# A change to a kernel

A Trainium2 kernel in raw Bass. Each change is traced through the code before it is run; then its result is given, and at the end why.

## The inputs

From the reference program:

~~~python
D_MODEL = 2048
BATCH = 1
SEQ = 256
DEPTH = 2
CHUNK = 64
Q_BLOCK = 128
HA = 8
A_NOPE = 128
A_ROPE = 64
A_V = 128
Q_RANK = 384
KV_RANK = 128
ROPE_THETA = 10000.0
HB = 4
B_DH = 64
HC = 4
C_DH = 128
LEFT_CHUNKS = 8
REL_CLIP = 256
REL_SIZE = REL_CLIP + CHUNK
MIX_WIDTH = HA * A_V + HB * 2 * B_DH + HC * C_DH
IN_SIZES = (Q_RANK, KV_RANK, A_ROPE,
            HB * 2 * B_DH, HB * 2 * B_DH, HB * 2 * B_DH,
            HC * C_DH, HC * C_DH, HC * C_DH)
IN_WIDTH = sum(IN_SIZES)
D_FF = 4 * D_MODEL
EPS = 1e-6
NEG = -1e30
DEPTH_2 = 1
N_META = 16
HEAD_DIM = 64
ATTN_WIDTH = D_MODEL // 2
N_HEADS = ATTN_WIDTH // HEAD_DIM
N_KV_HEADS = N_HEADS // 4
KV_GROUP = N_HEADS // N_KV_HEADS
KV_WIDTH = N_KV_HEADS * HEAD_DIM
SSM_WIDTH = D_MODEL - ATTN_WIDTH
SSM_GROUP_CH = 16
SSM_GROUPS = SSM_WIDTH // SSM_GROUP_CH
SSM_STATE = 64
WINDOW = 128
BLOCK = 128
PAD = BLOCK - N_META
D_FF_2 = 4 * D_MODEL
IN_WIDTH_2 = ATTN_WIDTH + 2 * KV_WIDTH + SSM_WIDTH
NORM_EPS = 1e-6
def setup_inputs(seed=0):
    out = dict(first_inputs(seed))
    for name, value in second_inputs(seed + 1).items():
        if name != "x":
            out[name + "_2"] = value
    return out
def setup_inputs(seed=0):
    import zlib
    import numpy as np
    out = dict(_drawn_inputs(seed))
    spreads = {}
    factors = {'attn_norm': 3.108,
     'q_a_norm': 8.0,
     'kv_a_norm': 8.0,
     'lambda_q2': 5.735,
     'diff_subln': 4.989,
     'rel_bias': 6.687,
     'ssm_lambda_re_2': 200.0,
     'ssm_lambda_im_2': 38.464,
     'ssm_log_step_2': 41.728,
     'ssm_b_re_2': 52.624,
     'ssm_b_im_2': 53.128,
     'ssm_c_re_2': 54.672,
     'ssm_c_im_2': 53.616}
    for name, (base, spread) in spreads.items():
        noise = np.random.default_rng([zlib.crc32(name.encode()), seed]).standard_normal(out[name].shape)
        drawn = base * np.exp(spread * noise) if base else spread * noise
        out[name] = __import__('jax').numpy.asarray(drawn.astype(out[name].dtype))
    for name, factor in factors.items():
        out[name] = (out[name] * factor).astype(out[name].dtype)
    return out
~~~

## The kernel

This version passes the check below. Parts that the changes do not touch are left out, as marked.

~~~python
from contextlib import ExitStack
import numpy as np
import concourse.bass as bass
from concourse import mybir
F32 = mybir.dt.float32
F32R = mybir.dt.float32r
ALU = mybir.AluOpType
ACT = mybir.ActivationFunctionType
AX_X = mybir.AxisListType.X
RADD = bass.bass_isa.ReduceOp.add
P = 128
D = 2048
KT = D // P
S = 256
META = 16
# ... lines 16 to 49 left out
C_IN = 15
C_MLA = 3
C_O = 8
C_UP = 8
FCH = 4
C_FFN = FCH * 2 * C_UP
C_LAYER = C_IN + C_MLA + C_O + C_FFN
R_LAYER = C_LAYER - C_MLA
C_IN2, C_GLU, C_O2 = 10, 2, 8
C_ALL = DEPTH * C_LAYER + C_IN2 + C_GLU + C_O2 + C_FFN
CW = 256
CE = KT * CW
W = 512
NC = D // W
# ... lines 64 to 90 left out
def build(nc, stream, params, tables, tables2, cbias, xrow, gfin, metaT, smat, out, stabs, urow, yrow):
# ... lines 92 to 100 left out
    raw = [place(f"raw{i}", [P, KT, CW]) for i in range(2)]
    hi = [place(f"w_hi{i}", [P, KT, P], F32R) for i in range(2)]
# ... lines 103 to 106 left out
    xg_hi, xg_lo = xg[:, 0], xg[:, 1]
# ... lines 108 to 114 left out
    ones = place("ones", [P, P])
# ... lines 116 to 132 left out
    def par_at(name, i=0, n=1):
        return par[:, bass.ds(COLS[name] + i, n)]
# ... lines 135 to 137 left out
    ident = table("ident")
# ... lines 139 to 259 left out
    with ExitStack() as ctx:
        bank = [ctx.enter_context(nc.psum_tensor(f"bank{i}", [P, 512], F32)) for i in range(8)]
        def sem(name):
            return ctx.enter_context(nc.semaphore(name))
        par_landed = sem("par_landed")
        ident_landed = sem("ident_landed")
# ... lines 266 to 272 stand in the diff
        evac_done = sem("evac_done")
        low_out = sem("low_out")
        folded = sem("folded")
        const_ready = sem("const_ready")
        lam_chain = sem("lam_chain")
        lam_sum = sem("lam_sum")
        lam_exp = sem("lam_exp")
        xhi_ready = sem("xhi_ready")
        xlo_ready = sem("xlo_ready")
        sq_ready = sem("sq_ready")
        xt_done = sem("xt_done")
# ... lines 284 to 410 left out
        TILES_LAYER = 2 * R_LAYER
# ... lines 412 to 417 left out
        C2_LAYER = C_LAYER // 2
# ... lines 419 to 429 left out
        SSM_HALVES = {5: (0,), 6: (1,), 7: (2,), 8: (3,), 9: (4,), 10: (5,), 11: (6, 7), 12: (8,), 13: (9,), 14: (10, 11),
                      15: (12,), 16: (13,), 17: (14, 15)}
        SSM_SPLITS = {7: 0, 9: 1, 11: 2, 12: 3, 14: 4, 15: 5, 17: 6, 18: 7}
        SSM_ADDED = {9: 0, 12: 1, 15: 2, 18: 3}
        SSM_SUMS = 6
# ... lines 435 to 440 stand in the diff
        END = -1
        def gated_tiles(t):
            return [4 * (t // 2) + 2 * e + t % 2 for e in range(2)]
        def evacuated(T):
            return T + 6
        def pair_free(T, c):
            return evacuated(T - 3) if c == 0 else evacuated(T - 5)
        def bank_free(T, t):
            return evacuated(T - t - (5 if t < 2 else 1))
        def multiplied(T):
            return T + 3
        def lo_count(T, half):
            return 2 * T + half + 9
        def chunk_landed(c2):
# ... lines 455 to 472 stand in the diff
                    for i in range(2):
                        load_behind(l * R_LAYER + 2 * q + i, l * C_LAYER + 2 * q + i + 2, i)
                load_behind(l * R_LAYER + C_IN - 1, l * C_LAYER + C_IN + 1, 0)
                sp.wait_ge(uq_done, 14 * l + RAW0_FREE)
                load(l * C_LAYER + 18, 0)
                sp.wait_ge(uq_done, 14 * l + RAW0_FREE + 1)
                sp.dma_start(unread[:], stream[l * C_LAYER + 17][:, CE - 32:]).then_inc(landed[1], 16)
                sp.wait_ge(uq_done, 14 * l + RAW1_FREE)
                load(l * C_LAYER + 19, 1)
                c0, R0 = l * C_LAYER + 20, l * R_LAYER + C_IN
                def pair(n, between=None):
                    load_behind(R0 + n, c0 + n, 0)
                    if between is not None:
                        between()
                    load_behind(R0 + n + 1, c0 + n + 1, 1)
                def load_matrices(i):
                    sp.dma_start(sbc[:], smat[i]).then_inc(smat_landed, 16)
                def first_matrices():
                    sp.wait_ge(olo_ready, OTHERS * l + OTHERS)
                    sp.wait_ge(onlo_ready, HB * l + HB)
                    load_matrices(4 * l)
                def store_tables(i):
                    sp.wait_ge(tabs_out, i + 1)
                    sp.dma_start(stabs[i][:, 0:TAB_F], tabs[:]).then_inc(tabs_stored, 16)
                    sp.dma_start(stabs[i][:, TAB_F:TAB_ALL].rearrange("p (e j n) -> p e j n", e=2, j=PT),
# ... lines 498 to 501 left out
                with sp.Fori(0, 5) as q:
                    pair(6 + 2 * q)
                with sp.Fori(0, FCH - 1) as f:
                    def tables_and_matrices():
                        store_tables(4 * l + f)
                        load_matrices(4 * l + f + 1)
                    pair(16 + 16 * f, tables_and_matrices)
                    with sp.Fori(0, 7) as q:
                        pair(18 + 16 * f + 2 * q)
# ... lines 511 to 516 stand in the diff
            def load_drive(i):
                sp.dma_start(drv[i % 2][:].rearrange("p e j n -> p (e j n)"), stabs[i][:, TAB_E:TAB_TRIG]).then_inc(drv_landed[i % 2], 16)
            def load_trig(i):
# ... lines 520 to 526 stand in the diff
            load_drive(0)
            load_trig(0)
            load_drive(1)
            load_trig(1)
            chunk(2)
            load_readout(0)
            sp.wait_ge(u_landed[0], 16)
            load_trig(2)
            load_readout(1)
            sp.wait_ge(u_landed[1], 16)
            for s in range(1, 12):
                if 0 <= s - 2 and s < T2:
                    sp.wait_ge(bu_done, s - 1)
                    load_drive(s)
                if s % 2 == 1 and s < 10:
                    chunk((s + 1) // 2 + 2)
                if 0 <= s - 3 and s < T2:
                    sp.wait_ge(state_ready, s - 2)
                    load_trig(s)
                if 0 <= s - 4 and s - 2 < T2:
                    sp.wait_ge(y_done, s - 3)
                    load_readout(s - 2)
            with sp.Fori(0, (C_ALL - B2 - 8) // 2) as q:
                for i in range(2):
                    load_behind(R2 + 6 + 2 * q + i, B2 + 8 + 2 * q + i, i)
            T_LAST = T_FFN2 + 2 * T_UP * FCH - T_UP
            for c in range(NC):
                for m in range(2):
                    sp.wait_ge(evac_done, evacuated(T_LAST + 4 * c + 2 * m + 1))
                    sp.dma_start(out[:, m, W * c:W * c + W], x[:, m, W * c:W * c + W]).then_inc(stored, 16)
            sp.wait_ge(stored, 32 * NC)
        @block.tensor
        def _(pe):
            pe.sem_inc(tile_done, 2)
            def mm(o, a, b, start, stop):
                return pe.matmul(o, a, b, start=start, stop=stop, skip_group_check=True)
            def row_with_meta(b, j, k):
                mm(bank[b][:, 0:L2], hi[j][:, k, :], xg[:, 0, k, :], k == 0, False)
                mm(bank[b][:, 0:L2], hi[j][:, k, :], xg[:, 1, k, :], False, False)
                return mm(bank[b][:, 0:L2], lo[j][:, k, :], xg[:, 0, k, :], False, k == KT - 1)
            def paired_row(b, j, k):
                o = bank[b][:, 0:2 * S].rearrange("p (e n) -> p e n", e=2)
                mm(o, hi[j][:, k, :], xg[:, :, k, META:], k == 0, False)
                return mm(bank[b][:, 0:S], lo[j][:, k, :], xg[:, 0, k, META:], False, k == KT - 1)
            def tile(T, b, j, before=None, free=None, row=paired_row, counts=1):
                pe.wait_ge(evac_done, evacuated(T - 4) if free is None else free)
                for h in range(2):
                    pe.wait_ge(lo_ready, lo_count(T, h))
                    for k in range(8 * h, 8 * h + 8):
                        if before is not None:
                            before(k)
                        last = row(b, j, k)
                last.then_inc(tile_done, counts)
            wide_hi, wide_lo = ([v[j][:].rearrange("p k n -> p (k n)").rearrange("p (k n) -> p k n", n=W) for j in range(2)]
                                for v in (hi, lo))
            def last_wide(T, c, k0):
                for m in range(2):
                    for i in range(4):
                        if m == 0 and i % 2 == 0:
                            pe.wait_ge(lo_ready, lo_count(T, i // 2))
                        k = (k0 + 12 + i) % KT
# ... lines 588 to 593 left out
            def wide(T, c, t, k0, before=None):
                if t == 0:
                    pe.wait_ge(evac_done, pair_free(T, c))
                for i in range(4):
                    if i % 2 == 0:
                        pe.wait_ge(lo_ready, lo_count(T, i // 2))
                    k = (k0 + 4 * t + i) % KT
# ... lines 601 to 609 left out
            def wide_values(T, t, free):
                def row(i, m):
                    k = 4 * t + i
                    x_hi, x_lo = (xg[:, e, k, META + P * m:META + P * m + P] for e in range(2))
                    mm(bank[m][:], x_hi, wide_hi[t % 2][:, i, :], k == 0, False)
                    mm(bank[m][:], x_hi, wide_lo[t % 2][:, i, :], False, False)
                    return mm(bank[m][:], x_lo, wide_hi[t % 2][:, i, :], False, k == KT - 1)
                pe.wait_ge(lo_ready, lo_count(T, 0))
                for m in range(2):
                    if t == 0:
                        pe.wait_ge(evac_done, free[m])
                    for i in range(2):
                        row(i, m)
                pe.wait_ge(lo_ready, lo_count(T, 1))
# ... lines 624 to 627 left out
            def out_half(T, t, h, b, k0):
                pe.wait_ge(lo_ready, lo_count(T, h))
                for i in (2 * h, 2 * h + 1):
                    k = k0 + 4 * t + i
                    for m in range(2):
                        o = bank[b + m][:]
                        a_hi, a_lo = (v[:, k, P * m:P * m + P] for v in (act_hi, act_lo))
                        mm(o, a_hi, wide_hi[t][:, i, :], t == 0 and i == 0, False)
                        mm(o, a_hi, wide_lo[t][:, i, :], False, False)
# ... lines 637 to 648 stand in the diff
                    if k == 4 and turn is not None:
                        pe.wait_ge(evac_done, turn)
                        turn_x(n, NC - 1)
                    if k % 4 == 0 or k > 12:
                        pe.wait_ge(xlo_ready, KT * n + (k + 4 if k < 12 else k + 1))
                return wait
            def spread(i):
                pe.wait_ge(xlo_ready, 2 * KT * i + KT)
                pe.wait_ge(diag_ready, i + 1)
                mm(bank[4][:, 0:S], ones[:], diag[:].rearrange("p m n -> p (m n)"), True, True).then_inc(spread_done, 1)
            def widened(Tb, k0, n=None, before=None, tables=None):
                for c in range(NC):
                    for t in range(4):
# ... lines 662 to 665 left out
                        if n is not None and c and t == 0:
                            if c == 1 and tables is not None:
                                pe.wait_ge(tabs_out, tables)
                            pe.wait_ge(evac_done, evacuated(Tb + 4 * c - 1))
                            turn_x(n, c - 1)
            def ups(Tb, n=None):
                for t in range(4):
                    tile(Tb + t, t, t % 2, residual_ready(n, evacuated(Tb - 1)) if n is not None and t == 0 else None,
# ... lines 674 to 677 left out
            def ssm_tables(i):
                pe.wait_ge(mats_ready, i + 1)
                for e in range(2):
                    for j in range(PT):
                        pe.transpose(bank[4 + e][:, P * j:P * j + P], gmat[:, e, j, :], ident)
# ... lines 683 to 687 left out
            def ffn(T0, H0, n, n_next=None, i0=None):
# ... lines 689 to 698 left out
                    ups(T0 + 2 * T_UP * f)
                    if i0 is not None:
                        ssm_tables(i0 + f)
                    widened(T0 + 2 * T_UP * f + T_UP, 0, None, hidden_ready(f))
                ups(T0 + 2 * T_UP * (FCH - 1))
# ... lines 704 to 717 stand in the diff
                for t in range(4):
                    wide_values(T0 + VB + t, t, (evacuated(T0 + 8), evacuated(T0 + 9)))
                for t in range(2):
                    tile(T0 + QC + t, 2 + t, t, None, evacuated(T0 + 11))
                flat = [raw[i][:].rearrange("p k n -> p (k n)") for i in range(2)]
# ... lines 723 to 725 left out
                def fill(p, between=None):
                    i = FILL_ORDER[p]
                    if p < 2:
                        pe.wait_ge(evac_done, evacuated(T0 + (VC + 3, T_O - 1)[p]))
                    else:
                        pe.wait_ge(uq_out, 14 * l + p - 1)
                    if p == 0:
                        pe.wait_ge(const_ready, 1)
                        pe.wait_ge(tab_landed, 16)
                        pe.wait_ge(cn_ready, l + 1)
                        pe.wait_ge(landed[0], chunk_landed(l * C2_LAYER + 8))
                    if p == RAW0_FREE:
                        pe.wait_ge(landed[1], chunk_landed(l * C2_LAYER + 7))
                    if i < 10:
                        for n in (2 * i, 2 * i + 1):
# ... lines 741 to 743 left out
                            for k, w in enumerate(ws):
# ... lines 745 to 751 left out
                def sums(h):
                    pe.wait_ge(osq_ready, HB * l + h + 1)
                    mm(bank[2 + h % 2][:, 256:512], ones[:], osq[:, h, :], True, True).then_inc(oss_done, 1)
                def scores(u):
# ... lines 756 to 771 left out
                    for i, (q, k) in enumerate(parts):
                        mm(s[:, 0:128], q[:, 0:128], k[:, 0:128], i == 0, i == len(parts) - 1)
                    for i, (q, k) in enumerate(parts):
# ... lines 775 to 824 left out
                for m in range(2, UNITS - MLA0 + 3):
                    unit_step(MLA0 + m, MLA0, UNITS)
                    for w in OUT_HALVES.get(m, ()):
# ... lines 828 to 832 left out
                        elif w % 4 == 0:
                            pe.wait_ge(evac_done, evacuated(T0 + T_O + w // 2 - 1))
                        out_half(T0 + T_O + w // 2, w // 2 % 2, w % 2, 2, 8)
                pe.wait_ge(pt_ready, GROUPS * l + GROUPS)
                for c in range(NC):
                    if c % 2:
                        pe.wait_ge(evac_done, evacuated(T0 + T_O + 8 + 2 * c - 3))
                    for t in range(2):
# ... lines 841 to 844 left out
                        if c and t == 0:
                            pe.wait_ge(evac_done, evacuated(T0 + T_O + 8 + 2 * c - 1))
# ... lines 847 to 858 left out
            def read_out(i):
# ... lines 860 to 863 left out
                else:
                    pe.wait_ge(evac_done, evacuated(T_B2))
# ... lines 866 to 880 left out
            for s in range(SLOTS):
# ... lines 882 to 894 left out
                if s in VT2:
                    a = VT2.index(s)
                    pe.wait_ge(kstd_ready, 2)
                    pe.wait_ge(evac_done, evacuated(T_B2 + V0 + a))
# ... lines 899 to 902 left out
                    pe.transpose(bank[3][0:META, 256:384], v2[:, a, 256:L2], ident).then_inc(v2t_done, 1)
                if s in KSW:
# ... lines 905 to 910 left out
                    mm(bank[3][64:128, 0:L2], ident[:, 0:64], k2_own[:, a, 0, :], True, True).then_inc(ks_done, 1)
# ... lines 912 to 932 left out
            def values2(h):
                pe.wait_ge(pt2_ready, h + 1)
                if h % 2 == 0:
                    pe.wait_ge(alo_ready, h // 2 - 1) if h >= 4 else pe.wait_ge(evac_done, evacuated(T_GLU - 1))
# ... lines 937 to 943 left out
                mm(o[:, S - META:S], vm2[:, c:c + 64], w[:, 0:16], False, True).then_inc(pv2_done, 1)
            def gate_half(t, e):
                T = T_GLU + t
                if e == 0:
# ... lines 948 to 952 left out
                    else:
                        pe.wait_ge(evac_done, evacuated(T - 2))
                    pe.wait_ge(lo_ready, lo_count(T, 1))
# ... lines 956 to 968 left out
            for s in range(-2, H2 + 3):
# ... lines 970 to 975 left out
                for n, g in enumerate(GATE_HALVES.get(s, ())):
# ... lines 977 to 979 left out
                for w in SSM_HALVES.get(s, ()):
                    if w == 0:
                        pe.wait_ge(slo_ready, 4)
                        pe.wait_ge(evac_done, evacuated(T_O2 - 1))
                    elif w == 2:
                        pe.wait_ge(slo_ready, T2)
                    elif w % 4 == 0:
                        pe.wait_ge(evac_done, evacuated(T_O2 + w // 2 - 1))
# ... lines 988 to 994 left out
            for c in range(NC):
                if c % 2:
                    pe.wait_ge(evac_done, evacuated(T_O2 + T2 + 2 * c - 3))
                for t in range(2):
# ... lines 999 to 1002 left out
                    if c and t == 0:
                        pe.wait_ge(evac_done, evacuated(T_O2 + T2 + 2 * c - 1))
                        turn_x(5, c - 1)
# ... lines 1006 to 1012 left out
        def _(act):
            act.dma_start(ident, tables[:, 0:P]).then_inc(ident_landed, 16)
            act.dma_start(par[:], params).then_inc(par_landed, 16)
            def split(T, c2, r, j, more=0):
                if j == 0:
                    act.wait_ge(landed[r], chunk_landed(c2))
                act.wait_ge(tile_done, T + 1)
                for h in range(2):
                    act.activation(hi[j][:, 8 * h:8 * h + 8, :], raw[r][:, 8 * h:8 * h + 8, P * j:P * j + P], ACT.Copy)\
                        .then_inc(hi_ready, 1 + more * h)
            flat_hi, flat_raw = ([v[j][:].rearrange("p k n -> p (k n)") for j in range(2)] for v in (hi, raw))
            def split_wide(T, c2, r, j):
                if j == 0:
                    act.wait_ge(landed[r], chunk_landed(c2))
                act.wait_ge(tile_done, T + 1)
# ... lines 1028 to 1037 stand in the diff
                        act.wait_ge(sq_ready, 2 * NC * n + 2 * c + m - 1)
                    act.activation(sqj[m][:], x[:, m, W * c:W * c + W], ACT.Square, accum_out=ss[:, m, c:c + 1]).then_inc(sq_ready, 1)
            def squared_final(l, c):
                for m in range(2):
                    act.wait_ge(xgf_ready, 2 * NC * l + 2 * c + m + 1)
                    act.activation(xgf[m][:], xgf[m][:], ACT.Square, accum_out=ssf[:, m, c:c + 1]).then_inc(sqf_ready, 1)
            def root(n):
                act.wait_ge(ss_ready, n + 1)
                act.activation(std, st, ACT.Sqrt, bias=eps, scale=1.0 / D).then_inc(std_ready, 1)
            def low_to(T, b, dst, counts=1):
                act.wait_ge(tile_done, multiplied(T))
                act.activation(dst, bank[b][:, S:2 * S], ACT.Copy).then_inc(low_out, counts)
            def up(T0, c2, f, q, t, H0, to_wide=False):
# ... lines 1051 to 1055 left out
                else:
                    split(T + 2, c2 + C_UP * f + q + (t // 2 + 1) // 2, (1 + t // 2) % 2, t % 2)
                act.wait_ge(evac_done, evacuated(T))
                act.activation(act_hi[:, bass.ds(4 * q + t, 1), :], hid[t][:].rearrange("p (a n) -> p a n", a=1), ACT.Copy)\
# ... lines 1060 to 1066 left out
            def widened(Tb, c2, each=None, then=split):
# ... lines 1068 to 1078 left out
            def ssm_trig_table(i):
                act.wait_ge(phase4_ready, i + 1)
                act.activation(turn_n[:], phase[:], ACT.Abs).then_inc(abs4_ready, 1)
                act.activation(sin4, phase[:], ACT.Sin, scale=TWO_PI)
                act.wait_ge(abs4_ready, i + 1)
                act.activation(cos4, turn_n[:], ACT.Sin, scale=-TWO_PI, bias=half_pi).then_inc(ssm_trig, 1)
            def ssm_tables_out(i):
                act.wait_ge(mats_built, i + 1)
                for e in range(2):
                    act.activation(tab_e[:, e, :], bank[4 + e][:], ACT.Copy)
                act.wait_ge(feed_added, i + 1)
                built = bank[6][:].rearrange("p (j n) -> p j n", j=PT)
                for q in range(STRIDE):
                    r = slice(32 * q, 32 * q + 32)
                    last = act.activation(tab_t[r, :, 32 * q:P], built[r, :, 0:P - 32 * q], ACT.Copy)
                last.then_inc(tabs_out, 1)
            def ffn(T0, c2, H0, each=None, i0=None):
# ... lines 1096 to 1103 left out
                    ssm_trig_table(i0 + FCH - 1)
                ups(T0, c2, FCH - 1, H0)
                if i0 is not None:
                    ssm_tables_out(i0 + FCH - 1)
                widened(T0 + T_FFN_LAST, c2 + C_UP * (FCH - 1) + C_UP // 2, each, None if each is None else split)
# ... lines 1109 to 1128 stand in the diff
            with act.Fori(0, DEPTH) as l:
                T0, c0 = l * TILES_LAYER, l * C2_LAYER
                root(2 * l)
                def project(j, b, counts=1):
                    low_to(T0 + j, b, proj[:, bass.ds(j, 1), :].rearrange("p a n -> p (a n)"), counts)
                for c in range(3):
                    for j in range(2):
                        project(2 * c + j, (2 * c + j) % 4)
                        split(T0 + 2 * c + j + 2, c0 + (c + 1) // 2, (c + 1) % 2, j)
                act.wait_ge(evac_done, evacuated(T0 + QT))
                act.activation(csq[:], proj[:, 0:4, :], ACT.Square).then_inc(csq_ready, 1)
                for j in range(2):
                    project(6 + j, 2 + j)
                    split(T0 + 8 + j, c0 + 2, 0, j)
                act.wait_ge(cssb_ready, l + 1)
                for i, n in enumerate((Q_RANK, KV_RANK)):
                    act.activation(cstd[:, i, :], cssb[:, i, :], ACT.Sqrt, bias=eps, scale=1.0 / n).then_inc(cstd_ready, 1)
                for j in range(2):
                    project(8 + j, j)
                    split(T0 + 10 + j, c0 + 2, 1, j)
                act.activation(dl[:], par_at("log_step", 0, PAIRS), ACT.Exp).then_inc(ssm_exp, 1)
                for q in range(2):
                    for t in range(10 + 4 * q, 14 + 4 * q):
                        if not VB <= t < VB + 4:
                            project(t, 2 + t % 2, 5 if t == VB - 1 else 1)
                        (split_wide if VB <= t + 2 < VB + 4 else split)(T0 + t + 2, c0 + (t + 2) // 4, t // 2 % 2 ^ 1, t % 2)
                    if q == 0:
                        act.wait_ge(ssm_chain, CHAIN * l + 4)
                        act.activation(mag[:], dr[:], ACT.Exp)
                        act.activation(mag4[:], dr[:], ACT.Exp, scale=float(STRIDE)).then_inc(ssm_exp, 1)
                    else:
# ... lines 1160 to 1163 left out
                        act.activation(cs[:], ab0[:], ACT.Sin, scale=-1.0, bias=half_pi).then_inc(ssm_exp, 1)
                dst = [rq[:, 0], rq[:, 1]] + [qn[:, 2 * i:2 * i + 2, :] for i in range(4)] + [kn[:, 2 * i:2 * i + 2, :] for i in range(4)]
                dst = [d.rearrange("p a n -> p (a n)") for d in dst] + [va[:, g // 2, 512 * (g % 2):512 * (g % 2) + 512] for g in range(4)]
                def fill_out(p):
                    act.wait_ge(uq_done, 14 * l + p + 1)
                    act.activation(dst[FILL_ORDER[p]], bank[(p + 1) % 2][:], ACT.Copy).then_inc(uq_out, 1)
                def sums_out(h):
                    act.wait_ge(oss_done, HB * l + h + 1)
                    act.activation(ostd[:, h, :], bank[2 + h % 2][:, 256:512], ACT.Copy).then_inc(ostd_ready, 1)
                def out_split(i):
                    split_wide(T0 + T_O + i, c0 + 9 + i // 4, i // 2 % 2, i % 2)
                def exps(u):
# ... lines 1176 to 1178 left out
                    for i, r in enumerate((slice(0, 128), slice(128, 384))):
# ... lines 1180 to 1182 left out
                def weights_out(g):
# ... lines 1184 to 1186 left out
                    act.activation(probT[g % 2][:], bank[6 + g % 2][:, 0:384], ACT.Copy).then_inc(pt_ready, 1)
                def output(g):
                    act.wait_ge(pv_done, GROUPS * l + g + 1)
                    o = bank[g % 2 if g >= 8 else 2 + g % 2][:, 0:256]
                    if g < HB:
                        act.activation(ob[:, g, :], o, ACT.Copy).then_inc(ob_ready, 1)
                        act.activation(osq[:, g, :], o, ACT.Square).then_inc(osq_ready, 1)
                    else:
                        act.activation(act_hi[:, mixed_tile(g), :], o, ACT.Copy).then_inc(ohi_ready, 1)
# ... lines 1196 to 1218 left out
                def normed_high(h):
                    act.wait_ge(on_ready, HB * l + h + 1)
                    act.activation(act_hi[:, 8 + h, :], ob[:, h, :], ACT.Copy).then_inc(onhi_ready, 1)
                for s in range(11, 17):
                    unit_step(s, 0, MLA0)
                    if s == 11:
# ... lines 1225 to 1227 left out
                        act.activation(ostd, ostd, ACT.Sqrt, bias=eps, scale=1.0 / P).then_inc(ostd_ready, 1)
# ... lines 1229 to 1259 left out
                act.activation(xg_hi[:, :, 0:META], mg[:], ACT.Copy).then_inc(meta_hi, 1)
# ... lines 1261 to 1267 left out
            act.activation(rstd[:, 0:META], rstd[:, 0:META], ACT.Sqrt, bias=eps, scale=1.0 / D).then_inc(mstd_ready, 1)
            act.wait_ge(ss_ready, 5)
            act.activation(std, sf, ACT.Sqrt).then_inc(std_ready, 1)
            act.activation(xstd, st, ACT.Sqrt, bias=eps, scale=1.0 / D).then_inc(xstd_ready, 1)
# ... lines 1272 to 1277 left out
            def feed(i):
                act.wait_ge(evac_done, evacuated(T_B2 + i))
# ... lines 1280 to 1283 left out
            def y_out(i):
# ... lines 1285 to 1287 left out
                act.activation(ys[i % 2][:], bank[2][:, 0:MT], ACT.Copy).then_inc(ys_ready, 1)
# ... lines 1289 to 1300 left out
            def gelu_tangent():
                act.wait_ge(gelu_in, 2)
                act.activation(gbuf[:], gbuf[:], ACT.Tanh, scale=float(np.sqrt(2.0 / np.pi))).then_inc(gelu_tanh, 1)
# ... lines 1304 to 1308 left out
            def query_squares(t):
                act.wait_ge(evac_done, evacuated(T_B2 + Q0 + t))
                act.activation(sq8[:, t, :], q2[:, t, :], ACT.Square).then_inc(qsq_ready, 1)
            for s in range(SLOTS):
# ... lines 1313 to 1318 left out
                if s - 1 in KSS:
                    a = KSS.index(s - 1)
                    act.wait_ge(kss_done, a + 1)
                    act.activation(ks[:, a, :], bank[3][:, 0:L2], ACT.Sqrt, bias=eps, scale=1.0 / HD2).then_inc(kstd_ready, 1)
                if s - 1 in VT2:
# ... lines 1324 to 1327 left out
                    act.activation(vm2[0:META, 128 * a:128 * a + 128], bank[3][0:META, 256:384], ACT.Copy).then_inc(v2t_out, 1)
                if s - 1 in KSW:
# ... lines 1330 to 1333 left out
                    act.activation(k2_high[64:128, a, :], bank[3][64:128, 0:L2], ACT.Copy).then_inc(ks_ready, 1)
# ... lines 1335 to 1339 left out
                if s + 1 in KSS:
                    a = KSS.index(s + 1)
                    act.wait_ge(evac_done, evacuated(T_B2 + K0 + a))
# ... lines 1343 to 1365 left out
            def gated_high(t):
                for n in gated_tiles(t):
                    act.activation(act_hi[:, n, :], gbuf[:, n, :], ACT.Copy, scale=par_at("ssm2_g", n)).then_inc(shi_ready, 1)
                    act.activation(sq8[:, n, :], gbuf[:, n, :], ACT.Square).then_inc(ssq_ready, 1)
            def half_root(i, b, e):
                act.wait_ge((ssum_done, asum_done)[i], 1)
                act.activation(hstd[:, i, :], bank[b][:, 0:2], ACT.Sqrt, bias=e[:], scale=1.0 / W2).then_inc(hroot_ready, 1)
            def heads_out(j):
                act.wait_ge(pv2_done, 2 * j + 2)
                one = bank[j % 2][:, 0:S]
                act.activation(act_hi[:, T2 + j, :], one, ACT.Copy, scale=par_at("attn2_g", j)).then_inc(ahi_ready, 1)
                act.activation(sqa[:, j, :], one, ACT.Square).then_inc(asq_ready, 1)
            def exps2(h):
# ... lines 1379 to 1381 left out
                for i, r in enumerate((slice(0, 145), slice(145, SBW))):
# ... lines 1383 to 1385 left out
            def weights2_out(h):
# ... lines 1387 to 1389 left out
                act.activation(pT2[h % 2][0:META, 0:32], bank[6 + h % 2][0:META, 0:32], ACT.Copy)
                act.activation(pT2[h % 2][:, 32:416], bank[6 + h % 2][:, 32:416], ACT.Copy).then_inc(pt2_ready, 1)
# ... lines 1392 to 1407 left out
            def before_mlp2(c):
                gained(5, c, "mlp2_g", 0)
                squared(5, c)
            for c in range(NC):
                for t in range(2):
# ... lines 1413 to 1416 left out
                    else:
                        split(T + 2, C2_B2 + 6 + i // 4, i // 2 % 2, t)
# ... lines 1419 to 1426 left out
        def _(dve):
            dve.sem_inc(lo_ready, 8)
            dve.sem_inc(evac_done, 5)
            def split(T, r, j):
                for h in range(2):
                    dve.wait_ge(hi_ready, 2 * T + h + 1)
                    dve.tensor_tensor(lo[j][:, 8 * h:8 * h + 8, :], raw[r][:, 8 * h:8 * h + 8, P * j:P * j + P],
                                      hi[j][:, 8 * h:8 * h + 8, :].bitcast(F32), ALU.subtract).then_inc(lo_ready, 1)
            flat_hi, flat_lo, flat_raw = ([v[j][:].rearrange("p k n -> p (k n)") for j in range(2)] for v in (hi, lo, raw))
            def split_wide_half(T, r, j, h):
                dve.wait_ge(hi_ready, 2 * T + h + 1)
                dve.tensor_tensor(flat_lo[j][:, 1024 * h:1024 * h + 1024], flat_raw[r][:, 2048 * j + 1024 * h:2048 * j + 1024 * h + 1024],
                                  flat_hi[j][:, 1024 * h:1024 * h + 1024].bitcast(F32), ALU.subtract).then_inc(lo_ready, 1)
            def split_half(T, r, j, h, counts=1):
# ... lines 1441 to 1450 stand in the diff
                dve.tensor_reduce(st, ss[:], AX_X, ALU.add).then_inc(ss_ready, 1)
            def rooted(n):
                dve.wait_ge(std_ready, n + 1)
                dve.reciprocal(rs, std).then_inc(rs_ready, 1)
            def spread(i, between):
                dve.wait_ge(rs_ready, 3 * i + 1)
                for m in range(2):
                    last = dve.tensor_scalar(diag[:, m, :], ident, rs[:, m:m + 1], None, ALU.mult)
# ... lines 1459 to 1461 left out
                dve.tensor_copy(rstd[:, META:], bank[4][:, 0:S]).then_inc(rstd_ready, 1)
# ... lines 1463 to 1467 left out
            def added(T, c, square=None, by_half=False):
# ... lines 1469 to 1471 left out
                for m in range(2):
                    one = x[:, m, W * c:W * c + W]
# ... lines 1474 to 1480 left out
            def widened(Tb, each=None, then=split_half, square=None):
                for c in range(NC):
                    for t in range(4):
# ... lines 1484 to 1486 left out
                        for h in range(2):
                            if i < 16:
                                split_wide_half(Tb + i, i // 2 % 2, i % 2, h)
# ... lines 1490 to 1499 left out
            def up(T0, F0, f, q, t, to_wide=False):
# ... lines 1501 to 1504 left out
                for h in range(2):
# ... lines 1506 to 1508 left out
                    if to_wide:
                        split_wide_half(T + 2, 0, t % 2, h)
                    else:
                        split_half(T + 2, (1 + t // 2) % 2, t % 2, h)
# ... lines 1513 to 1522 left out
            def ffn(T0, F0, n, each=None, i0=None):
# ... lines 1524 to 1529 left out
                if i0 is not None:
                    ssm_feedthrough(i0 + FCH - 1)
                widened(T0 + T_FFN_LAST, each, None if each is None else split_half, n)
            dve.wait_ge(par_landed, 16)
# ... lines 1534 to 1545 stand in the diff
            dve.wait_ge(lam_chain, 3)
            dve.tensor_tensor(nlam[:], lamd[:], par_at("laminit", 0, DEPTH), ALU.subtract).then_inc(lam_chain, 1)
            with dve.Fori(0, DEPTH) as l:
                T0 = l * TILES_LAYER
                def split_ahead(t, h):
                    r, e = t // 2 % 2 ^ 1, t % 2
                    if t + 2 in (*range(VB, VB + 4), *range(VC, VC + 4)):
                        split_wide_half(T0 + t + 2, r, e, h)
                    else:
                        split_half(T0 + t + 2, r, e, h, 3 if t + 2 == ROT and h else 1)
                def project(t, b, counts=1):
# ... lines 1557 to 1562 left out
                    dve.tensor_tensor(one, one, rstd[:, META:], ALU.mult).then_inc(evac_done, 2 if t == ROT else 1)
# ... lines 1564 to 1577 left out
                def first_tile():
                    fold(T0, 0, F_LAYER * l + 1, proj[:, 0, :])
                    split(T0 + 2, 1, 0)
# ... lines 1581 to 1588 left out
                for j in range(QT + 1):
                    g = par_at("qa_g", l * QT + j) if j < QT else par_at("kva_g", l)
# ... lines 1591 to 1672 left out
                for j in range(12):
                    if j == 0:
                        dve.wait_ge(evac_done, evacuated(T0 + QB + 3))
# ... lines 1676 to 1743 left out
            def query_tile(i):
# ... lines 1745 to 1748 left out
                dve.tensor_tensor(q2[:, i, :], q2[:, i, :], rstd[:, META:], ALU.mult).then_inc(evac_done, 1)
# ... lines 1750 to 1929 left out
        def _(pool):
# ... lines 1931 to 1938 left out
            pool.memset(eps, EPS).then_inc(const_ready, 1)
# ... lines 1940 to 1952 left out
            pool.tensor_tensor(par_at("attn_g", DEPTH * KT, KT), par_at("final_g", 0, KT), par_at("mix2_g", 0, KT), ALU.mult)\
                .then_inc(gain_ready, 1)
            pool.partition_all_reduce(rstd[:, 0:META], msum[:], P, RADD).then_inc(mss_ready, 1)
# ... lines 1956 to 2090 left out
            def hidden(T0, H0, f):
                with pool.Fori(0, C_UP // 2) as q:
                    for t in range(4):
                        H = H0 + T_UP * f + 4 * q + t
                        pool.wait_ge(evac_done, evacuated(T0 + 2 * T_UP * f + 4 * q + t))
# ... lines 2096 to 2099 left out
            for l in range(DEPTH):
# ... lines 2101 to 2114 left out
                def high_keys():
                    pool.wait_ge(evac_done, evacuated(T0 + KB + 3))
# ... lines 2117 to 2121 left out
                pool.wait_ge(evac_done, evacuated(T0 + ROT))
# ... lines 2123 to 2154 left out
                for c in range(NC):
                    for m in range(2):
                        if c:
                            pool.wait_ge(sqf_ready, 2 * NC * l + 2 * c + m - 1)
                        pool.wait_ge(evac_done, evacuated(T0 + T_FFN + T_FFN_LAST + 4 * c + 3))
# ... lines 2160 to 2162 left out
            pool.tensor_tensor(qk_g[:], par_at("q2_g"), par_at("k2_g"), ALU.mult).then_inc(mg_ready, 1)
# ... lines 2164 to 2167 left out
            pool.tensor_scalar(hb_glu[:], par_at("b_glu", 0, T2), 0.5, None, ALU.mult).then_inc(ssm_const, 1)
# ... lines 2169 to 2184 left out
            pool.wait_ge(evac_done, evacuated(T_GLU - 1))
            for i in range(2):
                pool.memset(pT2[i][:, 0:32], 0.0)
            for h in range(H2):
# ... lines 2189 to 2193 left out
                pool.tensor_copy(sb2[h % 2][:, SBW - 1:SBW], par_at("sinks", h)).then_inc(bias2_ready, 1)
# ... lines 2195 to 2213 left out
def feature_major(a):
    n, d = a.shape
    return a.T.reshape(d // P, P, n).transpose(1, 0, 2)
def columns(v):
    return v.reshape(-1, P).T
def chunks(w):
    return w.reshape(KT, P, -1, CW).transpose(2, 1, 0, 3).reshape(-1, P, CE)
def latent_chunk(q, kv):
    c = np.zeros((1, P, CE), np.float32)
    c[0, :, :QT * 768] = q.reshape(QT, P, 768).transpose(1, 0, 2).reshape(P, -1)
    c[0, :, QT * 768:QT * 768 + HA * P] = kv.reshape(P, -1)
    return c
def wide_chunks(w):
    return w.reshape(2, 8, P, -1, W).transpose(3, 0, 2, 1, 4).reshape(-1, P, CE)
def half_chunks(w):
    return w.reshape(2, 8, P, NC, W).transpose(0, 3, 2, 1, 4).reshape(-1, P, CE)
def by_channel(v, axis):
    n = v.shape[axis]
    order = np.arange(n).reshape(-1, PT, P // PT).transpose(0, 2, 1).ravel()
# ... lines 2233 to 2236 left out
def weight_stream(a):
    parts = []
    r0, rh = Q_RANK + KV_RANK, A_ROPE // 2
    for l in range(DEPTH):
        w = a["w_in"][l]
        rotary = np.tile(w[:, r0:r0 + A_ROPE], (1, 2))
        qb, kb, vb, qc, kc, vc = np.split(w[:, r0 + A_ROPE:], 6, 1)
        parts += [chunks(np.concatenate([w[:, :r0], qb, kb], 1)), wide_chunks(vb), chunks(np.concatenate([qc, kc], 1)), wide_chunks(vc),
                  chunks(np.concatenate([rotary, np.zeros((D, P), np.float32)], 1))]
        w = a["w_uq"][l].reshape(Q_RANK, HA, A_NOPE + A_ROPE)
        halves = [w[:, :, A_NOPE + rh * e:A_NOPE + rh * e + rh].reshape(Q_RANK, -1) for e in range(2)]
        w = np.concatenate(halves + [w[:, :, :A_NOPE].reshape(Q_RANK, -1)], 1)
        kv = a["w_ukv"][l].reshape(KV_RANK, HA, A_NOPE + A_V)
        parts += [latent_chunk(w[:, 768:], kv[:, :, :A_NOPE]), latent_chunk(w[:, :768], kv[:, :, A_NOPE:]), np.zeros((1, P, CE), np.float32)]
        parts.append(half_chunks(np.roll(a["w_o"][l], -1024, axis=0)))
        parts += ffn_chunks(a["w_up"][l], a["w_down"][l])
    w = a["w_in_2"][0]
    q, k, v, u = np.split(w, [W2, W2 + KV2 * HD2, W2 + 2 * KV2 * HD2], 1)
    parts += [chunks(by_channel(u, 1)), chunks(k), chunks(v), chunks(q)]
    parts.append(by_channel(by_channel(a["w_glu_2"][0], 0), 1).reshape(T2, P, 2, 512).transpose(2, 1, 0, 3).reshape(2, P, CE))
    w = np.concatenate([by_channel(a["w_out_2"][0][W2:], 0), a["w_out_2"][0][:W2]], 0)
# ... lines 2258 to 2263 stand in the diff
    m = np.zeros((P, NPAR), np.float32)
    def put(name, v, i=0):
        m[:v.shape[0], COLS[name] + i:COLS[name] + i + v.shape[1]] = v
    for l in range(DEPTH):
        put("attn_g", columns(a["attn_norm"][l]), l * KT)
        put("mlp_g", columns(a["mlp_norm"][l]), l * KT)
# ... lines 2270 to 2272 left out
        for i, n in enumerate(("lambda_q1", "lambda_k1", "lambda_q2", "lambda_k2")):
# ... lines 2274 to 2283 left out
    put("ssm_d4", np.tile(a["ssm_d_2"][0].reshape(PAIRS, 32).T, (STRIDE, 1)))
    put("b_glu", columns(by_channel(a["b_glu_2"][0], 0)))
    put("lam_re", a["ssm_lambda_re_2"][0].reshape(PAIRS, P).T)
    put("lam_im", a["ssm_lambda_im_2"][0].reshape(PAIRS, P).T)
    put("log_step", np.repeat(a["ssm_log_step_2"][0].reshape(PAIRS, 2), P // 2, axis=1).T)
    put("sinks", np.tile(a["attn_sinks_2"][0][None], (P, 1)))
    return m
def shape_tables():
# ... lines 2292 to 2298 left out
    put("ident", np.eye(P))
# ... lines 2300 to 2311 left out
    q = np.concatenate([np.tile(i[:, None] + META, (1, 144)), np.tile(i[:, None] + META + 128, (1, 272))], 1)
    k = np.concatenate([np.arange(144), np.arange(272)])[None, :]
    seen = (k <= q) & ((k < META) | (q - k < WINDOW))
# ... lines 2315 to 2332 left out
def arrays_of(inputs):
    a = {k: np.asarray(v) for k, v in inputs.items()}
    t, t2 = shape_tables()
    return {
        "stream": weight_stream(a), "params": small_params(a), "tables": t, "tables2": t2, "cbias": band_bias(a["rel_bias"]),
        "xrow": np.ascontiguousarray(a["x"][0].reshape(2, P, D).transpose(1, 0, 2)), "gfin": np.tile(a["final_norm"][None], (P, 1)),
# ... lines 2339 to 2353 left out
~~~

## The check

Each version is built for the chip and then run in the instruction-level simulator with its race detector on. The run must end, and the outputs must be finite and agree with the reference within bounds. A version can fail by a data race, a semaphore race, a deadlock, NaN or inf, wrong values, a read of memory that it has not written, or a refusal by the build. The simulator fills memory that was never written with NaN and refuses most reads of bytes that still belong to an earlier tile.

## Change 1, to the kernel above

~~~diff
--- before.py
+++ after.py
@@ -266,7 +266,7 @@
         tab_landed = sem("tab_landed")
         x_landed = [sem(f"x_landed{i}") for i in range(4)]
         landed = [sem(f"landed{i}") for i in range(2)]
-        half_landed = sem("half_landed")
+        first_landed = [sem(f"first_landed{i}") for i in range(2)]
         hi_ready = sem("hi_ready")
         lo_ready = sem("lo_ready")
         tile_done = sem("tile_done")
@@ -435,6 +435,7 @@
         FILLS = {11: (2,), 12: (3, 4), 13: (5, 6), 14: (7,), 15: (8, 9)}
         FILL_ORDER = (0, 1, 2, 10, 11, 12, 13, 6, 3, 4, 5, 7, 8, 9)
         RAW0_FREE, RAW1_FREE = 7, 14
+        WARM_FIRST, WARM_STEP = 7, 2
         OUT_HALVES = {2: (0, 1), 3: (2, 3), 4: (4, 5), 5: (6, 7), 6: (8, 9), 7: (10, 11), 8: (12, 13), 9: (14,), 10: (15,)}
         OUT_SPLITS = {3: 2, 4: 3, 5: 4, 6: 5, 7: 6, 8: 7, 9: 8, 11: 9}
         OUT_ADDED = {4: 0, 6: 1, 8: 2, 11: 3}
@@ -455,18 +456,18 @@
             return 16 * c2 + 16
         @block.sync
         def _(sp):
-            for c in range(NC):
-                sp.dma_start(x[:, :, W * c:W * c + W], xrow[:, :, W * c:W * c + W]).then_inc(x_landed[c], 16)
+            first = raw[0][:].rearrange("p k n -> p (k n)")
+            for h in range(2):
+                for c in (2 * h, 2 * h + 1):
+                    sp.dma_start(x[:, :, W * c:W * c + W], xrow[:, :, W * c:W * c + W]).then_inc(x_landed[c], 16)
+                sp.dma_start(first[:, 1024 * h:1024 * h + 1024], stream[0][:, 1024 * h:1024 * h + 1024]).then_inc(first_landed[h], 16)
+            sp.dma_start(first[:, 2048:], stream[0][:, 2048:]).then_inc(landed[0], 16)
             def load(c, i):
                 sp.dma_start(raw[i][:], stream[c].rearrange("p (k n) -> p k n", k=KT)).then_inc(landed[i], 16)
             def load_behind(R, c, i):
                 sp.wait_ge(lo_ready, 4 * R + 12)
                 load(c, i)
             with sp.Fori(0, DEPTH) as l:
-                sp.wait_ge(lo_ready, 4 * (l * R_LAYER - 2) + 12)
-                for h, at_half in enumerate((half_landed, landed[0])):
-                    sp.dma_start(raw[0][:, 8 * h:8 * h + 8, :], stream[l * C_LAYER][:, 2048 * h:2048 * h + 2048].rearrange("p (k n) -> p k n", n=CW))\
-                        .then_inc(at_half, 16)
                 load_behind(l * R_LAYER - 1, l * C_LAYER + 1, 1)
                 sp.dma_start(cbias_sb[:], cbias[l]).then_inc(cb_landed, 16)
                 with sp.Fori(0, (C_IN - 1) // 2) as q:
@@ -511,6 +512,7 @@
                 pair(16 + 16 * (FCH - 1), lambda: store_tables(4 * l + FCH - 1))
                 for q in range((C_LAYER - 20 - 66) // 2):
                     pair(66 + 2 * q)
+                load_behind((l + 1) * R_LAYER - 2, (l + 1) * C_LAYER, 0)
             B2, R2 = DEPTH * C_LAYER, DEPTH * R_LAYER
             def chunk(c):
                 load_behind(R2 + c - 2, B2 + c, c % 2)
@@ -520,7 +522,6 @@
                 sp.dma_start(trig[i % 3][:].rearrange("p a n -> p (a n)"), stabs[i][:, TAB_TRIG:TAB_T]).then_inc(trig_landed[i % 3], 16)
             def load_readout(i):
                 sp.dma_start(rdo[i % 2][:], stabs[i][:, TAB_T:TAB_ALL]).then_inc(rdo_landed[i % 2], 16)
-            chunk(0)
             chunk(1)
             sp.wait_ge(tabs_stored, 32 * T2 + 1)
             sp.wait_ge(tile_done, multiplied(T_B2 - 1))
@@ -637,12 +638,12 @@
                         last = mm(o, a_lo, wide_hi[t][:, i, :], False, t == 1 and i == 3)
                 if h == 1:
                     last.then_inc(tile_done, 1)
-            def turn_x(n, c):
+            def turn_x(n, c, b=4, free=-3):
                 for k in range(4 * c, 4 * c + 4):
-                    if c:
-                        pe.wait_ge(xlo_ready, KT * n + k - 3)
+                    if c and b:
+                        pe.wait_ge(xlo_ready, KT * n + k + free)
                     for m in range(2):
-                        last = pe.transpose(bank[4 + k % 4][:, P * m:P * m + P], x[:, m, P * k:P * k + P], ident)
+                        last = pe.transpose(bank[b + k % 4][:, P * m:P * m + P], x[:, m, P * k:P * k + P], ident)
                     last.then_inc(xt_done, 1)
             def residual_ready(n, turn=None):
                 def wait(k):
@@ -704,14 +705,27 @@
                 if i0 is not None:
                     ssm_tables(i0 + FCH - 1)
                 widened(T0 + T_FFN_LAST, 0, n_next, hidden_ready(FCH - 1), END if n_next is None else None if i0 is None else i0 + FCH)
+            def keep_warm(n):
+                for _ in range(n):
+                    mm(bank[7 if n > WARM_STEP else 3][:, 384:512], ones[:], ones[:], True, True)
+            pe.wait_ge(const_ready, 1)
+            keep_warm(WARM_FIRST)
             pe.wait_ge(ident_landed, 16)
-            for c in range(NC):
-                pe.wait_ge(x_landed[c], 16)
-                turn_x(0, c)
+            pe.wait_ge(x_landed[0], 16)
+            turn_x(0, 0)
+            pe.wait_ge(x_landed[1], 16)
+            turn_x(0, 1, 0)
+            for k in range(KT // 2):
+                pe.wait_ge(xlo_ready, k + 1)
+                if k < 6:
+                    keep_warm(WARM_STEP)
+            pe.wait_ge(x_landed[2], 16)
+            turn_x(0, 2, 4, -7)
+            pe.wait_ge(x_landed[3], 16)
             for l in range(DEPTH):
                 T0 = l * TILES_LAYER
                 for t in range(VB):
-                    tile(T0 + t, t % 4, t % 2, residual_ready(2 * l, evacuated(T0 - 1) if l else None) if t == 0 else None,
+                    tile(T0 + t, t % 4, t % 2, residual_ready(2 * l, evacuated(T0 - 1)) if t == 0 else None,
                          bank_free(T0 + t, t) if t < 4 else None)
                     if t == 1:
                         spread(l)
@@ -1028,10 +1042,10 @@
                 for h in range(2):
                     act.activation(flat_hi[j][:, 1024 * h:1024 * h + 1024], flat_raw[r][:, 2048 * j + 1024 * h:2048 * j + 1024 * h + 1024],
                                    ACT.Copy).then_inc(hi_ready, 1)
-            def gained(n, c, gain, g0):
+            def gained(n, c, gain, g0, b=4):
                 for k in range(4 * c, 4 * c + 4):
                     act.wait_ge(xt_done, KT * n + k + 1)
-                    act.activation(xg_hi[:, k, META:], bank[4 + k % 4][:, 0:S], ACT.Copy, scale=par_at(gain, g0 + k)).then_inc(xhi_ready, 1)
+                    act.activation(xg_hi[:, k, META:], bank[b + k % 4][:, 0:S], ACT.Copy, scale=par_at(gain, g0 + k)).then_inc(xhi_ready, 1)
             def squared(n, c, first=False):
                 for m in range(2):
                     if not first:
@@ -1109,20 +1123,23 @@
             act.wait_ge(par_landed, 16)
             act.wait_ge(const_ready, 1)
             act.activation(std[:, 0:1], eps, ACT.Square)
-            for c in range(NC - 1):
-                if c < 2:
-                    act.wait_ge(x_landed[c], 16)
-                    squared(0, c, c == 0)
-                gained(0, c, "attn_g", 0)
-            act.wait_ge(half_landed, 16)
-            act.activation(hi[0][:, 0:8, :], raw[0][:, 0:8, 0:P], ACT.Copy).then_inc(hi_ready, 1)
-            gained(0, NC - 1, "attn_g", 0)
+            def split_first(j, h):
+                act.activation(flat_hi[j][:, 1024 * h:1024 * h + 1024], flat_raw[0][:, 2048 * j + 1024 * h:2048 * j + 1024 * h + 1024],
+                               ACT.Copy).then_inc(hi_ready, 1)
+            gained(0, 0, "attn_g", 0)
+            gained(0, 1, "attn_g", 0, 0)
+            act.wait_ge(first_landed[0], 16)
+            split_first(0, 0)
+            gained(0, 2, "attn_g", 0)
+            act.wait_ge(first_landed[1], 16)
+            split_first(0, 1)
+            gained(0, 3, "attn_g", 0)
             act.wait_ge(landed[0], 16)
-            act.activation(hi[0][:, 8:KT, :], raw[0][:, 8:KT, 0:P], ACT.Copy).then_inc(hi_ready, 1)
-            split(1, 0, 0, 1)
-            for c in range(2, NC):
+            split_first(1, 0)
+            split_first(1, 1)
+            for c in range(NC):
                 act.wait_ge(x_landed[c], 16)
-                squared(0, c)
+                squared(0, c, c == 0)
             act.dma_start(tab[:, P:], tables[:, P:]).then_inc(tab_landed, 16)
             act.wait_ge(lam_sum, 1)
             act.activation(lame[:], lams[:], ACT.Exp).then_inc(lam_exp, 1)
@@ -1441,10 +1458,10 @@
                 dve.wait_ge(hi_ready, 2 * T + h + 1)
                 dve.tensor_tensor(lo[j][:, 8 * h:8 * h + 8, :], raw[r][:, 8 * h:8 * h + 8, P * j:P * j + P],
                                   hi[j][:, 8 * h:8 * h + 8, :].bitcast(F32), ALU.subtract).then_inc(lo_ready, counts)
-            def gained(n, c, gain, g0):
+            def gained(n, c, gain, g0, b=4):
                 for k in range(4 * c, 4 * c + 4):
                     dve.wait_ge(xhi_ready, KT * n + k + 1)
-                    dve.scalar_tensor_tensor(out=xg_lo[:, k, META:], in0=bank[4 + k % 4][:, 0:S], scalar=par_at(gain, g0 + k),
+                    dve.scalar_tensor_tensor(out=xg_lo[:, k, META:], in0=bank[b + k % 4][:, 0:S], scalar=par_at(gain, g0 + k),
                                              in1=xg_hi[:, k, META:].bitcast(F32), op0=ALU.mult, op1=ALU.subtract).then_inc(xlo_ready, 1)
             def summed(n):
                 dve.wait_ge(sq_ready, 2 * NC * n + 2 * NC)
@@ -1534,12 +1551,14 @@
             pairs = par_at("lamv", 0, DEPTH * 4).rearrange("p (l e v) -> p l e v", l=DEPTH, e=2)
             dve.tensor_tensor(lamp[:], pairs[:, :, :, 0], pairs[:, :, :, 1], ALU.mult).then_inc(lam_chain, 1)
             dve.tensor_tensor(gsub[:], par_at("subln", 0, DEPTH), par_at("laminit", DEPTH, DEPTH), ALU.mult).then_inc(lam_chain, 1)
-            for c in range(NC - 1):
-                gained(0, c, "attn_g", 0)
-            split_half(0, 0, 0, 0)
-            gained(0, NC - 1, "attn_g", 0)
-            split_half(0, 0, 0, 1)
-            split(1, 0, 1)
+            gained(0, 0, "attn_g", 0)
+            gained(0, 1, "attn_g", 0, 0)
+            split_wide_half(0, 0, 0, 0)
+            gained(0, 2, "attn_g", 0)
+            split_wide_half(0, 0, 0, 1)
+            gained(0, 3, "attn_g", 0)
+            for h in range(2):
+                split_wide_half(1, 0, 1, h)
             dve.wait_ge(ident_landed, 16)
             dve.wait_ge(lam_exp, 1)
             dve.tensor_tensor(lamd[:], lame[:, :, 1], lame[:, :, 0], ALU.subtract).then_inc(lam_chain, 1)
@@ -2258,6 +2277,7 @@
     parts.append(half_chunks(w))
     parts += ffn_chunks(a["w_up_2"][0], a["w_down_2"][0])
     s = np.concatenate(parts, 0)
+    s[0] = s[0].reshape(P, KT, 2, P).transpose(0, 2, 1, 3).reshape(P, CE)
     assert s.shape[0] == C_ALL
     return s
 def small_params(a):
~~~

### Trace

1. Hunks in order.
- `half_landed` becomes `first_landed[0..1]`. `WARM_FIRST, WARM_STEP = 7, 2` is added.
- SP: x chunks 0,1, then elements 0:1024 of `stream[0]`, x chunks 2,3, then 1024:2048, then 2048: on `landed[0]`. The load of each layer's chunk 0 moves to the end of the previous trip, and `chunk(0)` goes.
- PE: `turn_x` gains `b` and `free`. `keep_warm` writes bank 7 or bank 3, columns 384:512. The first turn uses banks 4-7, 0-3, 4-7, and its last quarter moves into tile 0.
- ACT and DVE: `gained` gains `b`. The first two tiles are split flat, and the squares move last.
- Host: `s[0]` is reordered to (p, j, k, n).

2. Chunk 0 layout. `raw` holds 16 x 256 = 4096 elements per partition. The host turns (k, j, n) into (j, k, n), so tile j, half h stands at 2048j + 1024h, length 1024. `split_first` and `split_wide_half` read exactly that range and write flat hi/lo at 1024h, which is k = 8h..8h+7. `row_with_meta` or `paired_row` then reads `hi[j][:, k, :]`. Only `s[0]` is reordered. Layer 1's chunk 0 is stream[90], in the old layout and read by the ordinary `split`. Values agree.

3. Are the three first loads covered? ACT waits `first_landed[0]`, then `first_landed[1]`, then `landed[0]` at 16, each semaphore having one DMA in flight. hi_ready goes 1, 2 (tile 0), 3, 4 (tile 1). DVE waits 2T+h+1 = 1, 2, 3, 4. The next load of raw[0], R = 0, chunk 2, waits lo_ready 12 = 8 + 4, after all four reads. Closed.

4. SP counts. C_LAYER = 15+3+8+64 = 90 and R_LAYER = 87. The last trip of `pair` is n = 68: R 83 and 84, chunks 88 and 89. Then `load_behind((l + 1) * R_LAYER - 2, ...)` gives R 85, chunk 90, raw[0]. The next layer's first line gives R 86, chunk 91, raw[1]. For l = 1 the new line gives R 172 = R2 - 2 and chunk 180 = B2, the same as the removed `chunk(0)`. `landed[0]` still gains one 16 per even-slot chunk, as `chunk_landed` expects. For l = 0, R = -1 waits lo_ready 8, met by `dve.sem_inc(lo_ready, 8)`.

5. Can the new startup deadlock? PE turns k = 0..3 and k = 4..7 with no xlo wait. ACT gains 0..7, DVE follows, xlo reaches 8, and PE turns k = 8..11. ACT splits half 0 and DVE gives lo_ready 9, so tile 0 can begin. At its k = 4, PE waits `evacuated(-1)` = 5, met by `dve.sem_inc(evac_done, 5)`, and `turn_x(0, 3)` waits xlo 9..12. DVE supplies those in `gained(0, 2)`, which needs xt_done 9..12, already done. Half 1 of tile 0 and `gained(0, 3)` follow. At k = 12 the tile waits xlo 13, at 13 xlo 14, up to 16, and DVE reaches them after xt 13..16. No cycle.

6. Bank reuse by the transposes. k = 8 writes bank 4, last read for k = 0; `free` = -7 gives xlo >= 1, and 8 is already reached. k = 12 waits xlo 9, after k = 8's reads. k = 4..7 use banks 0..3 for the first time. Tile 0 accumulates into bank 0 after xlo 8, so after k = 4's reads by ACT (xhi, awaited by DVE) and by DVE. These close.

7. `keep_warm` operands. `ones` is read after const_ready 1; its memset is in left-out pool lines. The older `spread` also reached `ones` through ACT's const_ready wait, xhi and xlo, so the same increment covers both. The seven first matmuls use bank 7, which no other engine has touched; the later transpose k = 3 into bank 7 is on PE too, in order. Closed for bank 7.

8. `keep_warm(WARM_STEP)`: n = 2, `7 if n > WARM_STEP` is false, so the bank is 3, columns 384:512. Does anyone use bank 3 then? `turn_x(0, 1, 0)` has put k = 7 into `bank[0 + 7 % 4]` = bank 3, columns 0:256, just before. The readers are ACT, `gained(0, 1, "attn_g", 0, 0)`, which waits only xt_done 8, and DVE for k = 7, which waits xhi 8.
First trip: PE waits xlo 1, then writes bank 3. Middle trip: xlo 4. Last trip with a write: k = 5, xlo 6. xlo 6 says DVE has finished k = 5 and ACT has finished at least k = 5. It says nothing of ACT's or DVE's k = 7 read. In the other direction, neither reader waits for `keep_warm`, which increments no semaphore; xt_done 8 comes from a transpose before it.

9. Do disjoint columns close it? The data bytes are disjoint: 384:512 against 0:256. The Trainium skill's PSUM page says that a TensorE write and a ScalarE or VectorE access in one bank and quadrant at once is a PSUM_COLLISION even at disjoint columns, and corrupts the reader. Both sides cover all four quadrants. An overlap is likely too: ACT runs ahead of DVE, since DVE's k waits for ACT's k, so while DVE works on k = 6 (xlo 6 just given) ACT can be on k = 7 in bank 3, exactly when PE issues the last pair. The `k < 6` limit keeps the writes ahead of DVE's usual time for k = 7, but not behind any semaphore, and does nothing for ACT. This suspicion stays open.

10. Could the start flag also hurt? `start=True` clears bits, not data, and the transposes of k = 7 do not accumulate. Tile 3 in bank 3 starts with k == 0. No value fault without a collision.

11. The squares. `squared(0, c, c == 0)` runs for c = 0..3, with sq_ready waits 2c+m-1 = 1, 2, ..6 for c = 1..3, each already incremented by ACT. The sum waits 8. x_landed[c] is awaited before each. The junk buffers keep their waits. `act.wait_ge(lam_sum, 1)` still follows; its producer is left out but the new ACT code before it waits on nothing of that chain. Closed.

12. Weighing. Layout, landing counts, startup order and transpose bank reuse all close. What remains is the warm-up write into bank 3 beside the unordered ACT and DVE reads of k = 7 there. Columns are disjoint, so a detector going purely by bytes would let it by; one that counts bank conflicts would report it at startup, before any output. The forecast is a data race of the bank-conflict kind.

Verdict before the run: it fails with a data race (chance of passing: 36 in 100).

### Result

The version failed with a data race.

~~~text
PsumBankConflict: PSUM bank conflict (core 0): PE WRITE(bank3) and the earlier Activation READ(bank3) both use PSUM bank 3, partitions 0-31, and nothing orders them: the earlier instruction is Activation instruction #11 and engine PE is only synchronized with Activation instructions through #4.
Prior Instruction I-13966 : ACT Activation wait:S[xt_done]>=8 out=[dt.float32r@xg_63_set+1920:[[8704, 128], [1, 256]]] in=[dt.float32@bank3_set:[[512, 128], [1, 256]], 0, dt.float32@par_66_set+7:[[320, 128], [1, 1]], 0] func=ActivationFunctionType.Copy  update:S[xhi_ready]++1
Current Instruction I-843 :  PE Matmult wait:S[xlo_ready]>=1 out=[dt.float32@bank3_set+384:[[512, 128], [1, 128]]] in=[dt.float32@ones_68_set:[[128, 128], [1, 128]], dt.float32@ones_68_set:[[128, 128], [1, 128]]] start_tensor_calc=True stop_tensor_calc=True tile_size=(128, 128) tile_position=(0, 0) 
~~~

## Trying a fix

Step 8 found it: the PE write at bank3+384 behind `xlo_ready` 1 meets the ACT read for k = 7. PE is ordered after Activation #4, k = 0, not #11. The write needs a bank whose readers that wait covers: bank 4, which held k = 0.

~~~diff
--- before.py
+++ after.py
@@ -708,5 +708,5 @@
             def keep_warm(n):
                 for _ in range(n):
-                    mm(bank[7 if n > WARM_STEP else 3][:, 384:512], ones[:], ones[:], True, True)
+                    mm(bank[7 if n > WARM_STEP else 4][:, 384:512], ones[:], ones[:], True, True)
             pe.wait_ge(const_ready, 1)
             keep_warm(WARM_FIRST)
~~~

Every step pair now follows `xlo_ready` 1, hence both reads of k = 0 in bank 4. Its next readers are those of k = 8, which wait `xt_done` 9, signalled by a PE transpose after the pairs. Columns 384:512 hold nothing live, and no count moves. The first seven stay in bank 7, before its transpose. The remaining risk is a later fault hidden by this early stop, in the moved loads or the flat split. Chance of passing: 90 in 100.

The patched version passed the check.

The pass confirms that the reported fault, a warm-up write beside reads that nothing orders against it, is gone under the detector; the patched version was not run on a chip. It cures the fault with a bank whose readers an existing wait already covers, so it adds no order and gives up no part of the change. No other printed place needs the same mend. The moved loads and the flat split passed along with it; no run tested either alone.

## Why change 1 failed

The deciding rule stands in both the message and the Trainium skill's PSUM page: accesses by two engines to one bank and quadrant must be ordered, even at disjoint columns.

Before the change PE issued no such dummy matmuls, and at startup `turn_x` wrote a used bank again only behind an `xlo_ready` count that covered its earlier reads.

The page says that colliding reads return wrong data on a chip; whether these two overlap in time there is not run.

The trace in hindsight. Steps 8 and 9 decided it and hold. The message reports the first pair of warm-up matmuls, which step 8 listed as its first trip; step 9 argued the overlap from the last pair, which no run shows. The result settles step 12's doubt: the detector counts bank conflicts, not only shared bytes. Step 7 rested on the left-out memset of `ones`. The patched version keeps the new layout, loads and startup order, so the closings in steps 2 to 6 and 11 agree with its pass. No second fault showed.

To carry over. When dummy matmuls are added to keep TensorE busy, list every ACT and DVE access to the chosen bank and quadrants, and find what orders each one before or after those matmuls. Unused columns in the same bank and quadrant give no protection.
